# First FFN entry: the RMS row scale moves behind the gate/up matmuls, the gain becomes a per-partition column, and the opening load and issue order is rebuilt

A Trainium2 kernel in Tile, reviewed for correctness before it was run.

## The reference

~~~python
import jax, jax.numpy as jnp
from jax import lax
import numpy as np
D_MODEL = 1024
BATCH = 1
SEQ = 256
DEPTH = 2
HEAD_DIM = 64
RET_HEADS = (3 * D_MODEL // 8) // HEAD_DIM
MOBA_HEADS = (3 * D_MODEL // 8) // HEAD_DIM
CONV_GROUPS = (D_MODEL // 4) // HEAD_DIM
RET_WIDTH = RET_HEADS * HEAD_DIM
MOBA_WIDTH = MOBA_HEADS * HEAD_DIM
CONV_WIDTH = CONV_GROUPS * HEAD_DIM
MIX_WIDTH = RET_WIDTH + MOBA_WIDTH + CONV_WIDTH
IN_WIDTH = 4 * RET_WIDTH + 3 * MOBA_WIDTH + 2 * CONV_WIDTH
D_FF = ((8 * D_MODEL // 3 + 255) // 256) * 256
RET_CHUNK = 256
RET_ROT_BASE = 10000.0
MOBA_BLOCK = 256
MOBA_TOPK = 3
MOBA_QBLOCK = 128
ROPE_THETA = 500000.0
ROPE_DIMS = HEAD_DIM // 4
CONV_KERNEL = 31
FFN_RES_WEIGHT = 0.5
EPS = 1e-6
PAD_MULT = 256
kernel_name = "hybrid_retention_moba_conformer_macaron"
def rms_norm(x, g):
    xf = x.astype(jnp.float32)
    y = xf * lax.rsqrt(jnp.mean(xf * xf, -1, keepdims=True) + EPS)
    return (y * g.astype(jnp.float32)).astype(x.dtype)
def swiglu(h, wg, wu, wd):
    return (jax.nn.silu(h @ wg) * (h @ wu)) @ wd
def to_heads(t, n_heads):
    b, s, _ = t.shape
    return t.reshape(b, s, n_heads, HEAD_DIM).transpose(0, 2, 1, 3)
def from_heads(t):
    b, h, s, d = t.shape
    return t.transpose(0, 2, 1, 3).reshape(b, s, h * d)
def rotary(x, pos, inv_freq):
    half = inv_freq.shape[0]
    n_rot = 2 * half
    ang = pos.astype(jnp.float32)[:, None, :, None] * inv_freq
    cos, sin = jnp.cos(ang), jnp.sin(ang)
    xr = x[..., :n_rot].astype(jnp.float32)
    x1, x2 = xr[..., :half], xr[..., half:]
    rot = jnp.concatenate([x1 * cos - x2 * sin, x2 * cos + x1 * sin], -1).astype(x.dtype)
    return jnp.concatenate([rot, x[..., n_rot:]], -1)
def retention(q, k, v):
    b, h, s, d = q.shape
    c = RET_CHUNK
    n = s // c
    log_gamma = jnp.log1p(-jnp.exp2(-5.0 - jnp.arange(h, dtype=jnp.float32)))
    lg = log_gamma[:, None]
    qc = q.reshape(b, h, n, c, d)
    kc = (k * (d ** -0.5)).reshape(b, h, n, c, d)
    vc = v.reshape(b, h, n, c, d)
    idx = jnp.arange(c, dtype=jnp.float32)
    rel = idx[:, None] - idx[None, :]
    decay_in = jnp.where(rel >= 0, jnp.exp(lg[:, :, None] * jnp.maximum(rel, 0.0)), 0.0)
    scores = jnp.einsum('bhncd,bhnmd->bhncm', qc, kc) * decay_in[None, :, None]
    inner = jnp.einsum('bhncm,bhnme->bhnce', scores, vc)
    w_state = jnp.exp(lg * (c - 1 - idx))
    kv = jnp.einsum('bhncd,hc,bhnce->bhnde', kc, w_state, vc)
    chunk_decay = jnp.exp(log_gamma * c).astype(kv.dtype)[None, :, None, None]
    def step(state, kv_i):
        return state * chunk_decay + kv_i, state
    _, prev = lax.scan(step, jnp.zeros((b, h, d, d), kv.dtype), jnp.moveaxis(kv, 2, 0))
    prev = jnp.moveaxis(prev, 0, 2)
    w_cross = jnp.exp(lg * (idx + 1.0))
    cross = jnp.einsum('bhncd,bhnde->bhnce', qc, prev) * w_cross[None, :, None, :, None]
    return (inner + cross).reshape(b, h, s, d)
def moba_attention(q, k, v):
    b, h, s, d = q.shape
    bs = MOBA_BLOCK
    nb = s // bs
    qb = MOBA_QBLOCK
    nq = s // qb
    topk = min(MOBA_TOPK, nb)
    scale = d ** -0.5
    kb = k.reshape(b, h, nb, bs, d)
    vb = v.reshape(b, h, nb, bs, d)
    kmean = jnp.mean(kb.astype(jnp.float32), axis=3)
    b_i = jnp.arange(b)[:, None, None]
    h_i = jnp.arange(h)[None, :, None]
    klocal = jnp.arange(bs)
    def one_qblock(args):
        qblk, qi = args
        qpos = qi * qb + jnp.arange(qb)
        own = (qi * qb) // bs
        gate = jnp.einsum('bhqd,bhnd->bhqn', qblk.astype(jnp.float32), kmean)
        gate = jnp.where(jnp.arange(nb) < own, gate, -jnp.inf)
        _, sel = lax.top_k(gate, topk)
        valid = sel < own
        k_own = lax.dynamic_index_in_dim(kb, own, axis=2, keepdims=False)
        v_own = lax.dynamic_index_in_dim(vb, own, axis=2, keepdims=False)
        s_own = jnp.einsum('bhqd,bhkd->bhqk', qblk, k_own).astype(jnp.float32) * scale
        causal = (own * bs + klocal)[None, :] <= qpos[:, None]
        s_list = [jnp.where(causal, s_own, -jnp.inf)]
        for j in range(topk):
            k_j = kb[b_i, h_i, sel[..., j]]
            s_j = jnp.einsum('bhqd,bhqkd->bhqk', qblk, k_j).astype(jnp.float32) * scale
            s_list.append(jnp.where(valid[..., j, None], s_j, -jnp.inf))
        p = jax.nn.softmax(jnp.concatenate(s_list, -1), axis=-1).astype(v.dtype)
        out = jnp.einsum('bhqk,bhkd->bhqd', p[..., :bs], v_own)
        for j in range(topk):
            v_j = vb[b_i, h_i, sel[..., j]]
            out = out + jnp.einsum('bhqk,bhqkd->bhqd', p[..., (j + 1) * bs:(j + 2) * bs], v_j)
        return out
    qs = jnp.moveaxis(q.reshape(b, h, nq, qb, d), 2, 0)
    outs = lax.map(one_qblock, (qs, jnp.arange(nq)))
    return jnp.moveaxis(outs, 0, 2).reshape(b, h, s, d)
def conv_module(a, gate, w, bias, ln_g, ln_b):
    bsz, s, c = a.shape
    u = a * jax.nn.sigmoid(gate)
    y = lax.conv_general_dilated(u, w[:, None, :], window_strides=(1,), padding=[(CONV_KERNEL - 1, 0)],
                                 dimension_numbers=('NWC', 'WIO', 'NWC'), feature_group_count=c) + bias
    yg = y.reshape(bsz, s, CONV_GROUPS, c // CONV_GROUPS).astype(jnp.float32)
    mu = jnp.mean(yg, -1, keepdims=True)
    var = jnp.mean(jnp.square(yg - mu), -1, keepdims=True)
    yn = ((yg - mu) * lax.rsqrt(var + EPS)).reshape(bsz, s, c) * ln_g.astype(jnp.float32) + ln_b.astype(jnp.float32)
    return jax.nn.silu(yn).astype(a.dtype)
def setup_inputs(seed: int = 0) -> dict:
    key = jax.random.key(seed)
    ks = jax.random.split(key, 20)
    f32 = jnp.float32
    def w(k, shape, fan_in):
        return jax.random.normal(k, shape, f32) * (fan_in ** -0.5)
    def gain(k, shape):
        return 1.0 + 0.02 * jax.random.normal(k, shape, f32)
    return {
        "x": jax.random.normal(ks[0], (BATCH, SEQ, D_MODEL), f32),
        "positions": jnp.broadcast_to(jnp.arange(SEQ, dtype=jnp.int32), (BATCH, SEQ)),
        "ffn1_norm": gain(ks[1], (DEPTH, D_MODEL)),
        "ffn1_wg": w(ks[2], (DEPTH, D_MODEL, D_FF), D_MODEL),
        "ffn1_wu": w(ks[3], (DEPTH, D_MODEL, D_FF), D_MODEL),
        "ffn1_wd": w(ks[4], (DEPTH, D_FF, D_MODEL), D_FF),
        "mix_norm": gain(ks[5], (DEPTH, D_MODEL)),
        "w_in": w(ks[6], (DEPTH, D_MODEL, IN_WIDTH), D_MODEL),
        "conv_w": w(ks[7], (DEPTH, CONV_KERNEL, CONV_WIDTH), CONV_KERNEL),
        "conv_b": 0.02 * jax.random.normal(ks[8], (DEPTH, CONV_WIDTH), f32),
        "conv_ln_g": gain(ks[9], (DEPTH, CONV_WIDTH)),
        "conv_ln_b": 0.02 * jax.random.normal(ks[10], (DEPTH, CONV_WIDTH), f32),
        "w_out": w(ks[11], (DEPTH, MIX_WIDTH, D_MODEL), MIX_WIDTH),
        "ffn2_norm": gain(ks[12], (DEPTH, D_MODEL)),
        "ffn2_wg": w(ks[13], (DEPTH, D_MODEL, D_FF), D_MODEL),
        "ffn2_wu": w(ks[14], (DEPTH, D_MODEL, D_FF), D_MODEL),
        "ffn2_wd": w(ks[15], (DEPTH, D_FF, D_MODEL), D_FF),
        "final_norm": gain(ks[16], (D_MODEL,)),
    }
def reference(x, positions, ffn1_norm, ffn1_wg, ffn1_wu, ffn1_wd, mix_norm, w_in, conv_w, conv_b,
              conv_ln_g, conv_ln_b, w_out, ffn2_norm, ffn2_wg, ffn2_wu, ffn2_wd, final_norm):
    s = x.shape[1]
    s_pad = ((s + PAD_MULT - 1) // PAD_MULT) * PAD_MULT
    pad = s_pad - s
    pos = jnp.pad(positions, ((0, 0), (0, pad)))
    half_ret = HEAD_DIM // 2
    ret_inv = RET_ROT_BASE ** (-jnp.linspace(0.0, 1.0, half_ret, dtype=jnp.float32))
    half_rope = ROPE_DIMS // 2
    rope_inv = ROPE_THETA ** (-jnp.arange(half_rope, dtype=jnp.float32) / half_rope)
    sizes = [RET_WIDTH] * 4 + [MOBA_WIDTH] * 3 + [CONV_WIDTH] * 2
    cuts = [int(c) for c in np.cumsum(sizes)[:-1]]
    for l in range(DEPTH):
        h = rms_norm(x, ffn1_norm[l])
        x = x + FFN_RES_WEIGHT * swiglu(h, ffn1_wg[l], ffn1_wu[l], ffn1_wd[l])
        h = rms_norm(x, mix_norm[l])
        z = jnp.pad(h @ w_in[l], ((0, 0), (0, pad), (0, 0)))
        rq, rk, rv, rg, mq, mk, mv, ca, cg = jnp.split(z, cuts, axis=-1)
        rq = rotary(to_heads(rq, RET_HEADS), pos, ret_inv)
        rk = rotary(to_heads(rk, RET_HEADS), pos, ret_inv)
        y_ret = retention(rq, rk, to_heads(rv, RET_HEADS)).astype(jnp.float32)
        y_ret = y_ret * lax.rsqrt(jnp.mean(y_ret * y_ret, -1, keepdims=True) + EPS)
        y_ret = jax.nn.silu(rg) * from_heads(y_ret).astype(rg.dtype)
        mq = rotary(to_heads(mq, MOBA_HEADS), pos, rope_inv)
        mk = rotary(to_heads(mk, MOBA_HEADS), pos, rope_inv)
        y_moba = from_heads(moba_attention(mq, mk, to_heads(mv, MOBA_HEADS)))
        y_conv = conv_module(ca, cg, conv_w[l], conv_b[l], conv_ln_g[l], conv_ln_b[l])
        mix = jnp.concatenate([y_ret, y_moba, y_conv], axis=-1)[:, :s]
        x = x + mix @ w_out[l]
        h = rms_norm(x, ffn2_norm[l])
        x = x + FFN_RES_WEIGHT * swiglu(h, ffn2_wg[l], ffn2_wu[l], ffn2_wd[l])
    return rms_norm(x, final_norm)
_drawn_inputs = setup_inputs
def setup_inputs(seed=0):
    import zlib
    import numpy as np
    out = dict(_drawn_inputs(seed))
    spreads = {}
    factors = {'ffn1_norm': 3.894,
     'conv_b': 3.068,
     'conv_ln_g': 24.933,
     'conv_ln_b': 24.69,
     'ffn2_norm': 5.451,
     'final_norm': 8.154,
     'mix_norm': 3.595}
    for name, (base, spread) in spreads.items():
        noise = np.random.default_rng([zlib.crc32(name.encode()), seed]).standard_normal(out[name].shape)
        drawn = base * np.exp(spread * noise) if base else spread * noise
        out[name] = __import__('jax').numpy.asarray(drawn.astype(out[name].dtype))
    for name, factor in factors.items():
        out[name] = (out[name] * factor).astype(out[name].dtype)
    return out
~~~

## The kernel before

This version passed the check below.

Parts that the change does not touch are left out, as marked.

~~~python
from collections import deque
import numpy as np
from contextlib import ExitStack
import concourse.bacc as bacc
import concourse.bass as bass
import concourse.tile as tile
from concourse import mybir
from concourse.bass_utils import run_bass_kernel_spmd
F32 = mybir.dt.float32
F32R = mybir.dt.float32r
BF16 = mybir.dt.bfloat16
I32 = mybir.dt.int32
AF = mybir.ActivationFunctionType
OP = mybir.AluOpType
AX = mybir.AxisListType
PSUM = bass.MemoryType.PSUM
D = 1024
S = 256
P = 128
L = 2
KT = D // P
NT = S // P
DFF = 2816
FT = DFF // P
H = 6
HD = 64
HW = H * HD
CW = 256
TAPS = 31
EPS = 1e-6
TAIL = 4
WBUFS = 10
SHIFT = 8
RBUFS = 3
CONV_WAIT = 14
MIX_ORDER = (3, 4, 5, 0, 1, 2, 6, 7)
NCONVW = L * 2 * TAPS
OFF_B = NCONVW
OFF_G = OFF_B + 2 * L
OFF_BT = OFF_G + 2 * L
NVEC = OFF_BT + 2 * L
class Kernel:
    def __init__(self, ctx, tc, a, out):
        self.tc, self.nc, self.a, self.out = tc, tc.nc, a, out
        ep = ctx.enter_context
        self.const = ep(tc.tile_pool(name="const", bufs=1))
        self.wp = ep(tc.tile_pool(name="wp", bufs=1))
        self.act = ep(tc.tile_pool(name="act", bufs=1))
        self.small = ep(tc.tile_pool(name="small", bufs=3))
        self.ps = ep(tc.tile_pool(name="ps", bufs=1, space=PSUM))
# ... lines 51 to 56 left out
    def ordered(self, on):
        if on:
            self.region = self.tc.manual_schedule()
            self.region.__enter__()
        else:
            self.region.__exit__(None, None, None)
    def name(self, s):
        self.n += 1
        return f"{s}_{self.n}"
    def bank(self, tag, bufs):
        return self.ps.tile([P, 512], F32, tag=tag, bufs=bufs, name=self.name(tag))
    def acc(self):
        return self.bank("acc", 4)
    def mmb(self):
        return self.bank("mm", 2)
    def trb(self):
        return self.bank("tr", 2)
    def stream_setup(self):
# ... lines 75 to 77 left out
        for l in range(L):
            for f in (2 * l, None, 2 * l + 1):
# ... lines 80 to 89 left out
                for p in range(1, FT // 2):
                    u += [(a["wgb"][f, 2 * p - 2 + i], 2048) for i in range(2)]
                    if p > 1:
                        u.append((a["wd"][f, p - 2], 2048))
                u += [(a["wd"][f, i], 2048) for i in range((FT - TAIL) // 2, FT // 2)]
        self.units = u
        self.raws = []
        self.npieces = 0
        self.live = 0
        self.ready = deque()
    def fetch(self):
        i = len(self.raws)
        src, n = self.units[i]
        raw = self.wp.tile([P, 2048], F32, tag="raw", bufs=RBUFS, name=self.name("raw"))
        parts = 4 if i < 2 else 1
        w = n // parts
        for j in range(parts):
            self.nc.sync.dma_start(raw[:, j * w:(j + 1) * w], src[:, j * w:(j + 1) * w])
        self.raws.append((raw, n // 2))
    def pump(self):
        nc = self.nc
        u, i = divmod(self.npieces, 2)
        if u == len(self.units) or self.live == WBUFS:
            return False
        while len(self.raws) < min(u + RBUFS, len(self.units)):
            self.fetch()
        raw, w = self.raws[u]
        c0 = SHIFT if u in self.wide else 0
        hi, lo = [self.wp.tile([P, 1024 + 64], F32R, tag=x, bufs=WBUFS, name=self.name(x))[:, c0:c0 + w] for x in ("whi", "wlo")]
        parts = 2 if u < 2 else 1
        p = w // parts
        for j in range(parts):
            c = slice(j * p, (j + 1) * p)
            src = raw[:, i * w + j * p:i * w + (j + 1) * p]
            nc.scalar.activation(hi[:, c], src, AF.Copy)
            nc.vector.tensor_tensor(lo[:, c], src, hi[:, c].bitcast(F32), op=OP.subtract)
        self.ready.append((hi, lo))
        self.npieces += 1
        self.live += 1
        return True
    def take(self, n):
        while len(self.ready) < n:
            assert self.pump()
        return [self.ready.popleft() for _ in range(n)]
    def free(self, n=1):
        self.live -= n
    def tick(self):
        if not self.hold:
            self.pump()
        for c in list(self.chains):
            self.advance(c)
    def advance(self, c):
        if callable(c[1]):
            if not c[1]():
                return
        else:
            c[1] -= 1
            if c[1] > 0:
# ... lines 148 to 154 left out
    def spawn(self, gen):
        c = [gen, 1]
        self.chains.append(c)
        self.run_chain(c)
    def need(self, *marks):
# ... lines 160 to 162 left out
    def has(self, *marks):
        return lambda: self.done.issuperset(marks)
    def split(self, hi, lo, src):
        self.nc.scalar.activation(hi, src, AF.Copy)
        self.nc.vector.tensor_tensor(lo, src, hi.bitcast(F32), op=OP.subtract)
    def mm3(self, out, ah, al, wh, wl, start, stop):
        mm = self.nc.tensor.matmul
        mm(out, ah, wh, start=start, stop=False)
        mm(out, ah, wl, start=False, stop=False)
        mm(out, al, wh, start=False, stop=stop)
    def mm2w(self, out, wh, wl, x, start, stop):
        mm = self.nc.tensor.matmul
        mm(out, wh, x, start=start, stop=False)
        mm(out[:, :S], wl, x[:, 0], start=False, stop=stop)
    def joined(self, new, ps):
        lo, v = new(), new()
        self.nc.scalar.activation(lo, ps[:, S:], AF.Copy)
        self.nc.vector.tensor_tensor(v, lo, ps[:, :S], op=OP.add)
        return v
    def load(self, name, shape, dt=F32, eng=None):
        t = self.const.tile(list(shape), dt, tag=name, name=name)
        (eng or self.nc.sync).dma_start(t, self.a[name])
        return t
    def setup(self):
        nc, c, a = self.nc, self.const, self.a
        self.mhalf = c.tile([P, 8], F32, tag="mhalf", name="mhalf")
        nc.gpsimd.memset(self.mhalf, -0.5)
        warm = c.tile([P, 8], F32, tag="warm", name="warm")
        nc.scalar.activation(warm, self.mhalf, AF.Silu)
        self.x = [c.tile([P, D], F32, tag=f"x{t}", name=f"x{t}") for t in range(NT)]
        for t in range(NT):
            for h in range(2):
                n = slice(h * 512, (h + 1) * 512)
                nc.sync.dma_start(self.x[t][:, n], a["x"][t][:, n])
        self.row = self.act.tile([P, D + 8], F32, tag="g", bufs=1, name="row")[0:1, :D]
        nc.scalar.dma_start(self.row, a["fgain"][0:1])
        self.ident = self.load("ident", (P, P), eng=nc.scalar)
    def start(self, st):
        nc, mm = self.nc, self.nc.tensor.matmul
        n = [st.state(t) for t in range(NT)]
        hT = st.hT
        n[0]["xr"] = n[0]["tile"]()
        sqs = [self.act.tile([P, 512], BF16, tag="sq", bufs=1, name=self.name("sq"))]
        z = self.scratch(BF16)
        ones = self.scratch()
        nc.vector.memset(z, 1.0)
        nc.vector.memset(ones[0:1, :P], 1.0)
        idle = self.mmb()
        def spin(n):
            for _ in range(n):
                mm(idle, z[:, :P], z, start=True, stop=True)
        spin(4)
        g = [self.acc() for _ in range(2)]
        for h in range(2):
            mm(g[h], ones[0:1, :P], self.row[:, h * 512:(h + 1) * 512], start=True, stop=True)
        spin(1)
        while len(self.raws) < RBUFS:
            self.fetch()
        def stats(t):
            n[t]["ss"] = ss = self.small.tile([P, 2], F32, tag="ss", name=self.name("ss"))
            e = self.small.tile([P, 1], F32, tag="e", name=self.name("e"))
            n[t]["r"] = r = self.small.tile([P, 1], F32, tag="r", name=self.name("r"))
            for h in range(2):
                sq = sqs.pop() if sqs else self.act.tile([P, 512], BF16, tag="sq", bufs=1, name=self.name("sq"))
                nc.scalar.activation(sq, self.x[t][:, h * 512:(h + 1) * 512], AF.Square, scale=1.0 / 32.0, accum_out=ss[:, h:h + 1])
            nc.gpsimd.tensor_scalar(e, ss[:, 0:1], EPS, None, op0=OP.add)
            nc.gpsimd.tensor_tensor(e, ss[:, 1:2], e, op=OP.add)
            nc.gpsimd.tensor_tensor(r, e, self.mhalf[:, :1], op=OP.pow)
        def rows(t, h):
            if (t, h) == (1, 0):
                n[t]["xr"] = n[t]["tile"]()
            c = slice(h * 512, (h + 1) * 512)
            nc.vector.scalar_tensor_tensor(n[t]["xr"][:, c], self.x[t][:, c], n[t]["r"], g[h], op0=OP.mult, op1=OP.mult)
        def turn(t, h):
            ps = n[t][h] = self.trb()
            for j in range(4):
                k = 4 * h + j
                nc.tensor.transpose(ps[:, j * P:(j + 1) * P], n[t]["xr"][:, k * P:(k + 1) * P], self.ident)
        def part(t, h):
            sl = (slice(None), slice(4 * h, 4 * h + 4), slice(t * P, (t + 1) * P))
            return hT[0][sl], hT[1][sl], n[t][h].rearrange("p (k s) -> p k s", k=4)
        def hT_hi(t, h):
            hi, lo, ps = part(t, h)
            nc.scalar.activation(hi, ps, AF.Copy)
        def hT_lo(t, h):
            hi, lo, ps = part(t, h)
            nc.vector.tensor_tensor(lo, ps, hi.bitcast(F32), op=OP.subtract)
        w = []
        for i in range(4):
            c0 = SHIFT
            w.append([self.wp.tile([P, 1024 + 64], F32R, tag=x, bufs=WBUFS, name=self.name(x))[:, c0:c0 + 1024] for x in ("whi", "wlo")])
        self.npieces += 4
        self.live += 4
        def weight(k):
            c = slice(k % 2 * 512, k % 2 * 512 + 512)
            hi, lo = w[k // 2]
            return hi[:, c], lo[:, c], self.raws[k // 4][0][:, k % 4 * 512:k % 4 * 512 + 512]
        def w_hi(k):
            hi, lo, raw = weight(k)
            nc.scalar.activation(hi, raw, AF.Copy)
        def w_lo(k):
            hi, lo, raw = weight(k)
            nc.vector.tensor_tensor(lo, raw, hi.bitcast(F32), op=OP.subtract)
        ps = [None, self.mmb()]
        ps[0] = idle
        def prod(t, k, a, b):
            ts = slice(t * P, (t + 1) * P)
            first, last = (k, a, b) == (0, 0, 0), (k, b) == (KT - 1, 1)
            mm(ps[t], hT[a][:, k, ts], weight(k)[b], start=first, stop=last)
        stats(0)
        stats(1)
        rows(0, 0)
        rows(0, 1)
        turn(0, 0)
        turn(0, 1)
        w_hi(0)
        hT_hi(0, 0)
        rows(1, 0)
        hT_lo(0, 0)
        w_hi(1)
        w_hi(2)
        hT_hi(0, 1)
        rows(1, 1)
        hT_lo(0, 1)
        for k in (0, 1):
            prod(0, k, 0, 0)
        for k in (0, 1):
            prod(0, k, 1, 0)
        turn(1, 0)
        w_hi(3)
        hT_hi(1, 0)
        w_lo(0)
        hT_lo(1, 0)
        for k in (2, 3):
            prod(0, k, 0, 0)
            prod(0, k, 1, 0)
        turn(1, 1)
        w_hi(4)
        w_hi(5)
        hT_hi(1, 1)
        w_lo(1)
        w_lo(2)
        hT_lo(1, 1)
        w_hi(6)
        w_hi(7)
        for k in range(3, KT):
            w_lo(k)
        for k in range(4):
            for a in range(2):
                prod(1, k, a, 0)
        for t in range(NT):
            for k in range(4, KT):
                for a in range(2):
                    prod(t, k, a, 0)
        self.first = ps, lambda t: [prod(t, k, 0, 1) for k in range(KT)]
    def held(self, tile, after):
        v = tile[:, 0:1]
        self.nc.gpsimd.tensor_copy(v if tile.dtype == F32 else v.bitcast(F32), after[:, 0:1].bitcast(F32))
    def setup_late(self, after):
        def late(tile, src):
            self.held(tile, after)
            self.nc.sync.dma_start(tile, src)
        c = self.const
        for n, shape, dt in (("pos", (P, NT), I32), ("inv", (P, 40), F32), ("vec", (P, NVEC), F32), ("decay", (P, H * 2 * P), F32)):
            t = c.tile(list(shape), dt, tag=n, name=n)
            late(t, self.a[n])
            setattr(self, n, t)
        self.mask16 = c.tile([P, 2 * P], BF16, tag="mask16", name="mask16")
        self.nc.vector.memset(self.mask16[:, 0:P], 0.0)
        with self.tc.tile_pool(name="masks", bufs=1) as w:
            mask = w.tile([P, P], F32, tag="mask", name="mask")
            late(mask, self.a["mask"])
            self.nc.vector.tensor_copy(self.mask16[:, P:], mask)
        self.ident16 = c.tile([P, P], BF16, tag="ident16", name="ident16")
        self.nc.vector.tensor_copy(self.ident16, self.ident)
    def tables(self):
        nc, c = self.nc, self.const
        n40 = NT * 40
        with self.tc.tile_pool(name="trig", bufs=1) as w:
            def tl(s):
                return w.tile([P, n40], F32, tag=s, name=s)
            posf = w.tile([P, NT], F32, tag="posf", name="posf")
            nc.vector.tensor_copy(posf, self.pos)
            ang = tl("ang")
            for t in range(NT):
                nc.vector.tensor_scalar(ang[:, t * 40:(t + 1) * 40], self.inv, posf[:, t:t + 1], None, op0=OP.mult)
            parts = []
            rest = 2.0 * np.pi
            rest_lo = 2.4492935982947064e-16
            for _ in range(5):
                m, e = np.frexp(rest)
                p = float(np.ldexp(np.floor(m * 4096.0), e - 12))
                parts.append(p)
                rest = rest - p
                if len(parts) == 4:
                    rest += rest_lo
            r = ang
            for it in range(2):
                q = tl(f"q{it}")
                nc.vector.tensor_scalar(q, r, float(1.0 / (2.0 * np.pi)), None, op0=OP.mult)
                nf = tl(f"n{it}")
                if it == 0:
                    ni = w.tile([P, n40], I32, tag="ni", name="ni")
# ... lines 366 to 369 left out
                    na, nb, ncc = tl("na"), tl("nb"), tl("ncc")
                    nc.vector.tensor_scalar(na, nf, m24, m24, op0=OP.add, op1=OP.subtract)
                    nc.vector.tensor_tensor(ncc, nf, na, op=OP.subtract)
                    nc.vector.tensor_scalar(nb, ncc, m12, m12, op0=OP.add, op1=OP.subtract)
                    nc.vector.tensor_tensor(ncc, ncc, nb, op=OP.subtract)
                    ns = (na, nb, ncc)
                else:
                    m0 = float(1.5 * 2.0 ** 23)
                    nc.vector.tensor_scalar(nf, q, m0, m0, op0=OP.add, op1=OP.subtract)
                    ns = (nf,)
                for i, p in enumerate(parts):
                    for j, k in enumerate(ns):
                        r2 = w.tile([P, n40], F32, tag="r", bufs=2, name=self.name("r"))
                        nc.vector.scalar_tensor_tensor(r2, k, -p, r, op0=OP.mult, op1=OP.add)
                        r = r2
                        yield 1
            lim = 3.1415925
            nc.vector.tensor_scalar(r, r, lim, -lim, op0=OP.min, op1=OP.max)
            sn, hs = tl("sn"), tl("hs")
            nc.scalar.activation(sn, r, AF.Sin)
            nc.scalar.activation(hs, r, AF.Sin, scale=0.5)
            cs = tl("cs")
            nc.vector.tensor_tensor(cs, hs, hs, op=OP.mult)
            nc.vector.tensor_scalar(cs, cs, -2.0, 1.0, op0=OP.mult, op1=OP.add)
            sn = sn.rearrange("p (t f) -> p t f", t=NT)
            cs = cs.rearrange("p (t f) -> p t f", t=NT)
            self.rc = c.tile([P, NT, 2, 32], F32, tag="rc", name="rc")
            self.rs = c.tile([P, NT, 2, 32], F32, tag="rs", name="rs")
            self.pc = c.tile([P, NT, 2, 8], F32, tag="pc", name="pc")
            self.pn = c.tile([P, NT, 2, 8], F32, tag="pn", name="pn")
            yield 1
            for tc_, ts_, lo, hi in ((self.rc, self.rs, 0, 32), (self.pc, self.pn, 32, 40)):
                for i in range(2):
                    nc.gpsimd.tensor_copy(tc_[:, :, i, :], cs[:, :, lo:hi])
                nc.gpsimd.tensor_scalar(ts_[:, :, 0, :], sn[:, :, lo:hi], -1.0, None, op0=OP.mult)
                nc.gpsimd.tensor_copy(ts_[:, :, 1, :], sn[:, :, lo:hi])
        self.done.add("tables")
    def rstd(self, ss, n):
        nc = self.nc
        m = self.small.tile([P, 8], F32, tag="ms", name=self.name("ms"))
        nc.gpsimd.tensor_scalar(m[:, :n], ss, EPS, None, op0=OP.add)
        r = self.small.tile([P, 8], F32, tag="rstd", name=self.name("rstd"))
        nc.gpsimd.tensor_tensor(r[:, :n], m[:, :n], self.mhalf[:, :n], op=OP.pow)
        return r
    def norm_half(self, t, h, g, n):
        nc = self.nc
        if h == 0:
            n["xr"] = n["tile"]()
            n["ss"] = self.small.tile([P, 2], F32, tag="ss", name=self.name("ss"))
            n["e"] = self.small.tile([P, 1], F32, tag="e", name=self.name("e"))
            n["r"] = self.small.tile([P, 1], F32, tag="r", name=self.name("r"))
        c = slice(h * 512, (h + 1) * 512)
        x, ss, e = self.x[t][:, c], n["ss"], n["e"]
        sq = self.act.tile([P, 512], BF16, tag="sq", bufs=1, name=self.name("sq"))
        nc.scalar.activation(sq, x, AF.Square, scale=1.0 / 32.0, accum_out=ss[:, h:h + 1])
        nc.vector.tensor_tensor(n["xr"][:, c], x, g[:, c], op=OP.mult)
        if h == 0:
            nc.gpsimd.tensor_scalar(e, ss[:, 0:1], EPS, None, op0=OP.add)
        else:
            nc.gpsimd.tensor_tensor(e, ss[:, 1:2], e, op=OP.add)
            nc.gpsimd.tensor_tensor(n["r"], e, self.mhalf[:, :1], op=OP.pow)
    def norm_scale(self, h, n):
        c = slice(h * 512, (h + 1) * 512)
        self.nc.vector.tensor_scalar(n["xr"][:, c], n["xr"][:, c], n["r"], None, op0=OP.mult)
    def norm_T(self, t, h, n, hT):
        ps = self.trb()
        for j in range(4):
            k = 4 * h + j
            self.nc.tensor.transpose(ps[:, j * P:(j + 1) * P], n["xr"][:, k * P:(k + 1) * P], self.ident)
        sl = (slice(None), slice(4 * h, 4 * h + 4), slice(t * P, (t + 1) * P))
        self.split(hT[0][sl], hT[1][sl], ps.rearrange("p (k s) -> p k s", k=4))
    def gain(self, src, eng=None, parts=1, after=None):
        g = self.act.tile([P, D + 8], F32, tag="g", bufs=1, name=self.name("g"))[:, :D]
        if after is not None:
            self.held(g, after)
        w = D // parts
        for i in range(parts):
            ap = bass.AP(tensor=src.tensor, offset=src.offset + i * w, ap=[[0, P], [1, w]])
            (eng or self.nc.scalar).dma_start(g[:, i * w:(i + 1) * w], ap)
        return g
    def new_hT(self):
        both = self.act.tile([P, KT, 2, S], F32R, tag="hT", bufs=2, name=self.name("hT"))
        return both[:, :, 0], both[:, :, 1], both
    def scratch(self, dt=F32):
        return self.act.tile([P, 512], dt, tag="hf", bufs=TAIL + 4, name=self.name("hf"))
    def projA(self, ps, t, hT, pieces, n, free):
        kk = KT // len(pieces)
        ts = slice(t * P, (t + 1) * P)
        for i, (wh, wl) in enumerate(pieces):
            wh = wh.rearrange("p (k n) -> p k n", k=kk)
            wl = wl.rearrange("p (k n) -> p k n", k=kk)
            for j in range(kk):
                k = i * kk + j
                self.mm3(ps[:, :n], hT[0][:, k, ts], hT[1][:, k, ts], wh[:, j], wl[:, j], k == 0, k == KT - 1)
            if free:
                self.free()
            self.tick()
    def ffn(self, f, cur, nxt):
        nc = self.nc
        hT = cur.hT
        ys = [[self.acc() for _ in range(2)] for _ in range(NT)]
        with self.tc.tile_pool(name=f"ffn{f}", bufs=1) as fp:
            hf = {}
            def new_hf(j):
                both = self.scratch(F32R)
                hf[j] = (both[:, :S], both[:, S:])
                return hf[j]
            def new_sh():
                return [fp.tile([P, 256], F32, tag=x, bufs=2, name=self.name(x)) for x in "sh"]
            def gated(t, ps, pt):
                s, h = new_sh()
                nc.scalar.activation(s, ps[:, 0:256], AF.Silu)
                nc.vector.tensor_tensor(h, s, ps[:, 256:512], op=OP.mult)
                yield 3
                for j in range(2):
                    nc.tensor.transpose(pt[:, j * S + t * P:j * S + (t + 1) * P], h[:, j * P:(j + 1) * P], self.ident)
                if t == 1:
                    for j in range(2):
                        self.split(*new_hf(j), pt[:, j * S:(j + 1) * S])
                    self.done.add(f"pair{f}")
            def first_pair():
                w = self.take(4)
                pt = self.trb()
                for t in range(NT):
                    self.need(cur.mark(t))
                    ps = self.mmb()
                    self.projA(ps, t, hT, w, 512, t == 1)
                    self.spawn(gated(t, ps, pt))
            def begun_pair():
                ps, rest = self.first
                pt = self.trb()
                for t in range(NT):
                    rest(t)
                    self.tick()
                    self.spawn(gated(t, ps[t], pt))
                self.free(4)
                self.tick()
            def single(j):
                s, h = new_sh()
                for gu, bank in enumerate((self.mmb, self.trb)):
                    ps = bank()
                    (w,) = self.take(1)
                    wh, wl = [x.rearrange("p (k n) -> p k n", k=KT) for x in w]
                    for k in range(KT):
                        self.mm2w(ps, wh[:, k], wl[:, k], hT[2][:, k], k == 0, k == KT - 1)
                        if k == 3:
                            self.tick()
                    self.free()
                    v = self.joined(lambda: fp.tile([P, S], F32, tag="part", bufs=4, name=self.name("part")), ps)
                    if gu == 0:
                        nc.scalar.activation(s, v, AF.Silu)
                    else:
                        nc.vector.tensor_tensor(h, s, v, op=OP.mult)
                        self.split(*new_hf(j), h)
                    self.tick()
            def down(j, t, w, halves=(0, 1)):
                hi, lo = hf[j]
                ts = slice(t * P, (t + 1) * P)
                wh, wl = w
                first, last = j == 0, j == FT - 1
                mm = nc.tensor.matmul
                for h in halves:
                    n = slice(h * 512, (h + 1) * 512)
                    mm(ys[t][h], hi[:, ts], wh[:, n], start=first, stop=False)
                    mm(ys[t][h], hi[:, ts], wl[:, n], start=False, stop=False)
                for h in halves:
                    n = slice(h * 512, (h + 1) * 512)
                    mm(ys[t][h], lo[:, ts], wh[:, n], start=False, stop=last)
            if f == 0:
                begun_pair()
            else:
                first_pair()
            self.ordered(False)
# ... lines 543 to 562 left out
            tail = self.take(TAIL)
            self.ordered(True)
            for t in range(NT):
                for h in range(2):
# ... lines 567 to 569 left out
                    xs = self.x[t][:, h * 512:(h + 1) * 512]
                    nc.vector.scalar_tensor_tensor(xs, ys[t][h], 0.5, xs, op0=OP.mult, op1=OP.add)
                    nxt.half(t, h)
            self.free(TAIL)
    def mix(self, l, cur, nxt):
        nc, a = self.nc, self.a
        hT = cur.hT
        mT = self.new_hT()
        with self.tc.tile_pool(name=f"mix{l}", bufs=1) as mp:
            def tl(tag, shape, bufs=1):
                return mp.tile(shape, F32, tag=tag, bufs=bufs, name=self.name(tag))
            def chunk(w, t, free):
                ps = self.mmb()
                self.projA(ps, t, hT, w, HW, free)
                return ps[:, :HW]
            def heads(x):
                return x.rearrange("p (h d) -> p h d", h=H)
            def transposed(z, dst, t):
                ps = self.trb()
                for j in range(3):
                    nc.tensor.transpose(ps[:, j * P:(j + 1) * P], z[:, j * P:(j + 1) * P], self.ident)
                nc.scalar.activation(dst[:, :, t * P:(t + 1) * P], ps[:, :HW].rearrange("p (k s) -> p k s", k=3), AF.Copy)
            def rope(ps, t, dst, scale, mark):
                z = tl("w", [P, HW], 5)
                nc.scalar.activation(z, ps, AF.Copy, scale=scale)
                zr = heads(z)[:, :, 0:16]
                sw = zr.rearrange("p h (i f) -> p h i f", i=2)[:, :, ::-1, :]
                t1, t2 = tl("r1", [P, H, 16], 2), tl("r2", [P, H, 16], 2)
                cb = self.pc[:, t].rearrange("p i f -> p (i f)")[:, None, :].to_broadcast([P, H, 16])
                sb = self.pn[:, t][:, None].to_broadcast([P, H, 2, 8])
                nc.gpsimd.tensor_tensor(t1, zr, cb, op=OP.mult)
                nc.gpsimd.tensor_tensor(t2.rearrange("p h (i f) -> p h i f", i=2), sw, sb, op=OP.mult)
                nc.gpsimd.tensor_tensor(zr, t1, t2, op=OP.add)
                yield 4
                transposed(z, dst, t)
                self.done.add(f"{mark}{t}{l}")
            def rot(ps, t, dst, mark):
                z, t2 = tl("w", [P, HW], 5), tl("w", [P, HW], 5)
                cb = self.rc[:, t].rearrange("p i f -> p (i f)")[:, None, :].to_broadcast([P, H, HD])
                sb = self.rs[:, t][:, None].to_broadcast([P, H, 2, 32])
                v4 = heads(ps).rearrange("p h (i f) -> p h i f", i=2)
                nc.vector.tensor_tensor(heads(z), heads(ps), cb, op=OP.mult)
                nc.vector.tensor_tensor(heads(t2).rearrange("p h (i f) -> p h i f", i=2), v4[:, :, ::-1, :], sb, op=OP.mult)
                nc.gpsimd.tensor_tensor(z, z, t2, op=OP.add)
                yield 6
                transposed(z, dst, t)
                self.done.add(f"{mark}{t}{l}")
            def values(tag, ps):
                v = tl(tag, [P, HW], 2)
                nc.scalar.activation(v, ps, AF.Copy)
                return v
            def groups(t):
                return [(0, 3)] if t == 0 else [(0, 2), (4, 1)]
            def hs(x, h, lo, hi):
                b = (h % 2) * HD
                return x[b:b + HD, h // 2, lo:hi]
            def moba_group(t, g0, nh, po, sums):
                nk = t + 1
                n = nk * P
                nb = nh * nk
                banks = [self.acc()[:, :nb * P].rearrange("p (h k) -> p h k", h=nh) for _ in range(2)]
                mask = self.mask16[:, 2 * P - n:][:, None, :].to_broadcast([P, nh, n])
                for sc in banks:
                    nc.tensor.matmul(sc, self.ident16, mask, start=True, stop=False)
# ... lines 634 to 638 left out
                for sc in banks:
                    nm = self.small.tile([P, 4], F32, tag="nm", name=self.name("nm"))
# ... lines 641 to 668 left out
            def moba(t):
                yield self.has(*[f"{x}{i}{l}" for x in ("mq", "mk") for i in range(t + 1)])
                po = self.acc()
                sums = self.small.tile([P, 8], F32, tag="sm", name=self.name("sm"))
# ... lines 673 to 676 left out
                rc = self.small.tile([P, 8], F32, tag="rc", name=self.name("rc"))
# ... lines 678 to 716 left out
            def ret(t):
# ... lines 718 to 725 left out
                ss = self.small.tile([P, 8], F32, tag="ss6", name=self.name("ss6"))
# ... lines 727 to 757 left out
            def conv():
# ... lines 759 to 774 left out
                G = 8
                pg = ps.rearrange("p (g c) -> p g c", g=G)
                sm = self.small.tile([P, 8], F32, tag="cs", name=self.name("cs"))
                nc.vector.tensor_reduce(sm, pg, axis=AX.X, op=OP.add)
                mu = self.small.tile([P, 8], F32, tag="cm", name=self.name("cm"))
# ... lines 780 to 786 left out
                vr = self.small.tile([P, 8], F32, tag="cv", name=self.name("cv"))
# ... lines 788 to 859 left out
            def resid(t, h):
                xs = self.x[t][:, h * 512:(h + 1) * 512]
                nc.vector.tensor_tensor(xs, xs, ys[t][h], op=OP.add)
                nxt.half(t, h)
            def outs(t, part):
                for i in part:
                    outp(t, i)
# ... lines 867 to 875 left out
            outs(0, range(6, 8))
            self.ordered(True)
            resid(0, 0)
            resid(0, 1)
# ... lines 880 to 888 left out
    def run(self):
        a = self.a
        steps = []
        for l in range(L):
            steps += [Into(self, a["fgain"][2 * l], 5, 3),
                      Into(self, a["mgain"][l], 5, 6),
                      Into(self, a["fgain"][2 * l + 1], 3, 3)]
        steps.append(Final(self, a["lgain"][0]))
        self.ordered(True)
        self.setup()
        self.start(steps[0])
# ... lines 900 to 905 left out
class Into:
# ... lines 907 to 912 left out
    def state(self, t):
        k = self.k
        if t == 0:
            self.hT = k.new_hT()
        return {"tile": lambda: k.act.tile([P, D + 120], F32, tag="xr", bufs=1, name=k.name("xr"))[:, :D]}
    def half(self, t, h):
# ... lines 919 to 930 left out
    def rest(self, t, n):
        w = self.wait[t]
        if t == 1:
            yield 3
            self.k.hold = False
            w -= 3
        if w:
            yield w
        self.k.norm_T(t, 0, n, self.hT)
        yield 1
        self.k.norm_T(t, 1, n, self.hT)
        self.k.done.add(self.mark(t))
class Final(Into):
    def __init__(self, k, src):
        super().__init__(k, src, 1, 1)
    def state(self, t):
        k = self.k
        if t == 0:
            self.y = k.act.tile([P, NT, D], F32, tag="hT", bufs=2, name=k.name("y"))
        return {"tile": lambda: self.y[:, t]}
    def finish(self, t, n):
        k = self.k
        k.norm_scale(0, n)
        c = slice(512, 1024)
        k.nc.scalar.activation(n["xr"][:, c], n["xr"][:, c], AF.Copy, scale=n["r"])
        k.nc.sync.dma_start(k.out[t][:, 0:512], n["xr"][:, 0:512])
        k.nc.scalar.dma_start(k.out[t][:, c], n["xr"][:, c])
def _consts():
    f = np.float32
# ... lines 960 to 970 left out
    mask = np.where(np.arange(P)[None, :] <= np.arange(P)[:, None], 0.0, -1e30).astype(f)
    return {"inv": inv, "decay": dec.reshape(P, -1), "mask": mask, "ident": np.eye(P, dtype=f)}
def _layout(i):
    A = lambda n: np.asarray(i[n])
    o = dict(_consts())
    o["x"] = A("x").reshape(NT, P, D)
    o["pos"] = np.ascontiguousarray(A("positions").reshape(NT, P).T)
    ffn = [(A(f"ffn{n}_wg")[l], A(f"ffn{n}_wu")[l], A(f"ffn{n}_wd")[l], A(f"ffn{n}_norm")[l]) for l in range(L) for n in (1, 2)]
    wga, wgb, wd = [], [], []
    for wg, wu, wdn, _ in ffn:
        gu = np.stack([wg.reshape(KT, P, DFF), wu.reshape(KT, P, DFF)], 2)
        first = gu[..., :256].transpose(1, 0, 2, 3).reshape(P, 2, 2048)
        wga.append(first.transpose(1, 0, 2))
        rest = gu[..., 256:].reshape(KT, P, 2, FT - 2, P)
        wgb.append(rest.transpose(3, 1, 2, 0, 4).reshape(FT - 2, P, 2048))
        wd.append(wdn.reshape(FT // 2, 2, P, D).transpose(0, 2, 1, 3).reshape(FT // 2, P, 2048))
    o["wga"], o["wgb"], o["wd"] = np.stack(wga), np.stack(wgb), np.stack(wd)
    o["fgain"] = np.stack([f[3] for f in ffn])
    o["mgain"] = A("mix_norm")
    o["lgain"] = A("final_norm").reshape(1, D)
    win = A("w_in")
    names = {"rq": 0, "rk": HW, "rv": 2 * HW, "rg": 3 * HW, "mq": 4 * HW, "mk": 5 * HW, "mv": 6 * HW}
    order = ["mq", "mk", "mv", "rq", "rk", "rv", "rg"]
    cols = [win[:, :, names[n]:names[n] + HW].reshape(L, 2, 4, P, HW).transpose(0, 1, 3, 2, 4).reshape(L, 2, P, 4 * HW) for n in order]
    o["win"] = np.stack(cols, 1)
    cv = win[:, :, 7 * HW:].reshape(L, KT, P, 2, CW)[:, :, :, ::-1].transpose(0, 3, 2, 1, 4).reshape(L, 2, P, 2048)
    o["wcv"] = cv
    wo = A("w_out").reshape(L, KT, P, D)[:, list(MIX_ORDER)]
    o["wout"] = wo.reshape(L, 4, 2, P, D).transpose(0, 1, 3, 2, 4).reshape(L, 4, P, 2048)
    cw = A("conv_w").transpose(0, 2, 1).reshape(L, 2, P, TAPS).transpose(2, 0, 1, 3).reshape(P, NCONVW)
    v = [cw] + [A(n).reshape(L, 2, P).transpose(2, 0, 1).reshape(P, 2 * L) for n in ("conv_b", "conv_ln_g", "conv_ln_b")]
    o["vec"] = np.concatenate(v, 1)
    return {k: np.ascontiguousarray(v) for k, v in o.items()}
def kernel(**inputs):
    arrays = _layout(inputs)
    nc = bacc.Bacc("TRN2", target_bir_lowering=False, num_devices=1, dynamic_dma_scratch_size=1024)
    aps = {n: nc.dram_tensor(f"in_{n}", v.shape, mybir.dt.from_np(v.dtype), kind="ExternalInput").ap() for n, v in arrays.items()}
    out = nc.dram_tensor("out_y", (NT, P, D), F32, kind="ExternalOutput").ap()
# ... lines 1009 to 1011 left out
    r = run_bass_kernel_spmd(nc, [{f"in_{n}": v for n, v in arrays.items()}], core_ids=[0])
    return r.results[0]["out_y"].reshape(1, S, D)
~~~

## The change

The change lets the first FFN begin its matmuls before the RMS statistics exist. Raw `x` is transposed, the gain is applied as a `[P, 1]` scalar while the transposed halves are split into high and low parts, and the row factor `r` is applied to the products instead. The token-major first pair takes `r` as a per-partition scalar; the feature-major singles multiply by a transposed broadcast kept in `rows[:, :S]`. The second half of `x` is loaded after the first weight unit, and the products are interleaved with the arriving pieces to keep the tensor engine fed.

~~~diff
--- before.py
+++ after.py
@@ -104,8 +104,10 @@
         parts = 4 if i < 2 else 1
         w = n // parts
         for j in range(parts):
             self.nc.sync.dma_start(raw[:, j * w:(j + 1) * w], src[:, j * w:(j + 1) * w])
+        if i == 0:
+            self.load_x(1)
         self.raws.append((raw, n // 2))
     def pump(self):
         nc = self.nc
         u, i = divmod(self.npieces, 2)
@@ -189,65 +191,60 @@
         nc.gpsimd.memset(self.mhalf, -0.5)
         warm = c.tile([P, 8], F32, tag="warm", name="warm")
         nc.scalar.activation(warm, self.mhalf, AF.Silu)
         self.x = [c.tile([P, D], F32, tag=f"x{t}", name=f"x{t}") for t in range(NT)]
+        self.load_x(0)
+        self.ident = self.load("ident", (P, P), eng=nc.scalar)
+        self.gcol = self.act.tile([P, D + 8], F32, tag="g", bufs=1, name="gcol")[:, :KT]
+        nc.scalar.dma_start(self.gcol, a["gcol"])
+    def load_x(self, h):
         for t in range(NT):
-            for h in range(2):
-                n = slice(h * 512, (h + 1) * 512)
-                nc.sync.dma_start(self.x[t][:, n], a["x"][t][:, n])
-        self.row = self.act.tile([P, D + 8], F32, tag="g", bufs=1, name="row")[0:1, :D]
-        nc.scalar.dma_start(self.row, a["fgain"][0:1])
-        self.ident = self.load("ident", (P, P), eng=nc.scalar)
+            n = slice(h * 512, (h + 1) * 512)
+            self.nc.sync.dma_start(self.x[t][:, n], self.a["x"][t][:, n])
     def start(self, st):
         nc, mm = self.nc, self.nc.tensor.matmul
         n = [st.state(t) for t in range(NT)]
         hT = st.hT
-        n[0]["xr"] = n[0]["tile"]()
+        self.rows = rows = n[0]["tile"]()
         sqs = [self.act.tile([P, 512], BF16, tag="sq", bufs=1, name=self.name("sq"))]
         z = self.scratch(BF16)
-        ones = self.scratch()
         nc.vector.memset(z, 1.0)
-        nc.vector.memset(ones[0:1, :P], 1.0)
         idle = self.mmb()
+        trs, ss, self.r = {}, [], []
         def spin(n):
             for _ in range(n):
                 mm(idle, z[:, :P], z, start=True, stop=True)
-        spin(4)
-        g = [self.acc() for _ in range(2)]
-        for h in range(2):
-            mm(g[h], ones[0:1, :P], self.row[:, h * 512:(h + 1) * 512], start=True, stop=True)
-        spin(1)
         while len(self.raws) < RBUFS:
             self.fetch()
-        def stats(t):
-            n[t]["ss"] = ss = self.small.tile([P, 2], F32, tag="ss", name=self.name("ss"))
+        def square(t, h):
+            if h == 0:
+                ss.append(self.small.tile([P, 2], F32, tag="ss", name=self.name("ss")))
+            sq = sqs.pop() if sqs else self.act.tile([P, 512], BF16, tag="sq", bufs=1, name=self.name("sq"))
+            nc.scalar.activation(sq, self.x[t][:, h * 512:(h + 1) * 512], AF.Square, scale=1.0 / 32.0, accum_out=ss[t][:, h:h + 1])
+        def rms(t):
             e = self.small.tile([P, 1], F32, tag="e", name=self.name("e"))
-            n[t]["r"] = r = self.small.tile([P, 1], F32, tag="r", name=self.name("r"))
-            for h in range(2):
-                sq = sqs.pop() if sqs else self.act.tile([P, 512], BF16, tag="sq", bufs=1, name=self.name("sq"))
-                nc.scalar.activation(sq, self.x[t][:, h * 512:(h + 1) * 512], AF.Square, scale=1.0 / 32.0, accum_out=ss[:, h:h + 1])
-            nc.gpsimd.tensor_scalar(e, ss[:, 0:1], EPS, None, op0=OP.add)
-            nc.gpsimd.tensor_tensor(e, ss[:, 1:2], e, op=OP.add)
+            r = self.small.tile([P, 1], F32, tag="r", name=self.name("r"))
+            nc.gpsimd.tensor_scalar(e, ss[t][:, 0:1], EPS, None, op0=OP.add)
+            nc.gpsimd.tensor_tensor(e, ss[t][:, 1:2], e, op=OP.add)
             nc.gpsimd.tensor_tensor(r, e, self.mhalf[:, :1], op=OP.pow)
-        def rows(t, h):
-            if (t, h) == (1, 0):
-                n[t]["xr"] = n[t]["tile"]()
-            c = slice(h * 512, (h + 1) * 512)
-            nc.vector.scalar_tensor_tensor(n[t]["xr"][:, c], self.x[t][:, c], n[t]["r"], g[h], op0=OP.mult, op1=OP.mult)
+            nc.vector.tensor_copy(rows[:, S + t * P:S + (t + 1) * P], r.to_broadcast([P, P]))
+            self.r.append(r)
         def turn(t, h):
-            ps = n[t][h] = self.trb()
+            ps = trs[t, h] = self.trb()
             for j in range(4):
                 k = 4 * h + j
-                nc.tensor.transpose(ps[:, j * P:(j + 1) * P], n[t]["xr"][:, k * P:(k + 1) * P], self.ident)
-        def part(t, h):
-            sl = (slice(None), slice(4 * h, 4 * h + 4), slice(t * P, (t + 1) * P))
-            return hT[0][sl], hT[1][sl], n[t][h].rearrange("p (k s) -> p k s", k=4)
+                nc.tensor.transpose(ps[:, j * P:(j + 1) * P], self.x[t][:, k * P:(k + 1) * P], self.ident)
+        def parts(t, h):
+            for j in range(4):
+                k = 4 * h + j
+                ts = slice(t * P, (t + 1) * P)
+                yield hT[0][:, k, ts], hT[1][:, k, ts], trs[t, h][:, j * P:(j + 1) * P], self.gcol[:, k:k + 1]
         def hT_hi(t, h):
-            hi, lo, ps = part(t, h)
-            nc.scalar.activation(hi, ps, AF.Copy)
+            for hi, lo, ps, g in parts(t, h):
+                nc.scalar.activation(hi, ps, AF.Copy, scale=g)
         def hT_lo(t, h):
-            hi, lo, ps = part(t, h)
-            nc.vector.tensor_tensor(lo, ps, hi.bitcast(F32), op=OP.subtract)
+            for hi, lo, ps, g in parts(t, h):
+                nc.vector.scalar_tensor_tensor(lo, ps, g, hi.bitcast(F32), op0=OP.mult, op1=OP.subtract)
         w = []
         for i in range(4):
             c0 = SHIFT
             w.append([self.wp.tile([P, 1024 + 64], F32R, tag=x, bufs=WBUFS, name=self.name(x))[:, c0:c0 + 1024] for x in ("whi", "wlo")])
@@ -268,54 +265,68 @@
         def prod(t, k, a, b):
             ts = slice(t * P, (t + 1) * P)
             first, last = (k, a, b) == (0, 0, 0), (k, b) == (KT - 1, 1)
             mm(ps[t], hT[a][:, k, ts], weight(k)[b], start=first, stop=last)
-        stats(0)
-        stats(1)
-        rows(0, 0)
-        rows(0, 1)
+        def ab(t, k):
+            prod(t, k, 0, 0)
+            prod(t, k, 1, 0)
+        spin(6)
+        square(0, 0)
         turn(0, 0)
+        turn(1, 0)
+        hT_hi(0, 0)
+        hT_lo(0, 0)
+        w_hi(0)
+        w_lo(0)
+        hT_hi(1, 0)
+        hT_lo(1, 0)
+        for k in range(1, 4):
+            w_hi(k)
+            w_lo(k)
+        square(1, 0)
+        spin(2)
+        ab(0, 0)
+        prod(1, 0, 0, 0)
+        prod(0, 0, 0, 1)
+        ab(0, 1)
+        prod(1, 0, 1, 0)
+        ab(1, 1)
+        for t in range(NT):
+            ab(t, 2)
         turn(0, 1)
-        w_hi(0)
-        hT_hi(0, 0)
-        rows(1, 0)
-        hT_lo(0, 0)
-        w_hi(1)
-        w_hi(2)
+        ab(0, 3)
+        turn(1, 1)
+        ab(1, 3)
         hT_hi(0, 1)
-        rows(1, 1)
         hT_lo(0, 1)
-        for k in (0, 1):
-            prod(0, k, 0, 0)
-        for k in (0, 1):
-            prod(0, k, 1, 0)
-        turn(1, 0)
-        w_hi(3)
-        hT_hi(1, 0)
-        w_lo(0)
-        hT_lo(1, 0)
-        for k in (2, 3):
-            prod(0, k, 0, 0)
-            prod(0, k, 1, 0)
-        turn(1, 1)
         w_hi(4)
-        w_hi(5)
+        w_lo(4)
         hT_hi(1, 1)
-        w_lo(1)
-        w_lo(2)
         hT_lo(1, 1)
-        w_hi(6)
-        w_hi(7)
-        for k in range(3, KT):
+        for k in range(5, KT):
+            w_hi(k)
             w_lo(k)
-        for k in range(4):
-            for a in range(2):
-                prod(1, k, a, 0)
         for t in range(NT):
-            for k in range(4, KT):
-                for a in range(2):
-                    prod(t, k, a, 0)
-        self.first = ps, lambda t: [prod(t, k, 0, 1) for k in range(KT)]
+            square(t, 1)
+            rms(t)
+        prod(1, 0, 0, 1)
+        for k in range(1, 4):
+            for t in range(NT):
+                prod(t, k, 0, 1)
+        for t in range(NT):
+            ab(t, 4)
+        for k in range(4, KT - 1):
+            for t in range(NT):
+                ab(t, k + 1)
+            for t in range(NT):
+                prod(t, k, 0, 1)
+        self.first = ps, lambda t: prod(t, KT - 1, 0, 1)
+    def spread(self):
+        ps = self.trb()
+        for t in range(NT):
+            ts = slice(t * P, (t + 1) * P)
+            self.nc.tensor.transpose(ps[:, ts], self.rows[:, S + t * P:S + (t + 1) * P], self.ident)
+        self.nc.scalar.activation(self.rows[:, :S], ps[:, :S], AF.Copy)
     def held(self, tile, after):
         v = tile[:, 0:1]
         self.nc.gpsimd.tensor_copy(v if tile.dtype == F32 else v.bitcast(F32), after[:, 0:1].bitcast(F32))
     def setup_late(self, after):
@@ -477,10 +488,14 @@
             def new_sh():
                 return [fp.tile([P, 256], F32, tag=x, bufs=2, name=self.name(x)) for x in "sh"]
             def gated(t, ps, pt):
                 s, h = new_sh()
-                nc.scalar.activation(s, ps[:, 0:256], AF.Silu)
-                nc.vector.tensor_tensor(h, s, ps[:, 256:512], op=OP.mult)
+                if f == 0:
+                    nc.scalar.activation(s, ps[:, 0:256], AF.Silu, scale=self.r[t])
+                    nc.vector.scalar_tensor_tensor(h, ps[:, 256:512], self.r[t], s, op0=OP.mult, op1=OP.mult)
+                else:
+                    nc.scalar.activation(s, ps[:, 0:256], AF.Silu)
+                    nc.vector.tensor_tensor(h, s, ps[:, 256:512], op=OP.mult)
                 yield 3
                 for j in range(2):
                     nc.tensor.transpose(pt[:, j * S + t * P:j * S + (t + 1) * P], h[:, j * P:(j + 1) * P], self.ident)
                 if t == 1:
@@ -497,12 +512,14 @@
                     self.spawn(gated(t, ps, pt))
             def begun_pair():
                 ps, rest = self.first
                 pt = self.trb()
+                self.pump()
                 for t in range(NT):
                     rest(t)
                     self.tick()
                     self.spawn(gated(t, ps[t], pt))
+                self.spread()
                 self.free(4)
                 self.tick()
             def single(j):
                 s, h = new_sh()
@@ -515,8 +532,10 @@
                         if k == 3:
                             self.tick()
                     self.free()
                     v = self.joined(lambda: fp.tile([P, S], F32, tag="part", bufs=4, name=self.name("part")), ps)
+                    if f == 0:
+                        nc.vector.tensor_tensor(v, v, self.rows[:, :S], op=OP.mult)
                     if gu == 0:
                         nc.scalar.activation(s, v, AF.Silu)
                     else:
                         nc.vector.tensor_tensor(h, s, v, op=OP.mult)
@@ -985,8 +1004,9 @@
         wgb.append(rest.transpose(3, 1, 2, 0, 4).reshape(FT - 2, P, 2048))
         wd.append(wdn.reshape(FT // 2, 2, P, D).transpose(0, 2, 1, 3).reshape(FT // 2, P, 2048))
     o["wga"], o["wgb"], o["wd"] = np.stack(wga), np.stack(wgb), np.stack(wd)
     o["fgain"] = np.stack([f[3] for f in ffn])
+    o["gcol"] = o["fgain"][0].reshape(KT, P).T
     o["mgain"] = A("mix_norm")
     o["lgain"] = A("final_norm").reshape(1, D)
     win = A("w_in")
     names = {"rq": 0, "rk": HW, "rv": 2 * HW, "rg": 3 * HW, "mq": 4 * HW, "mk": 5 * HW, "mv": 6 * HW}
~~~

## The check

The check is the build for the chip, then a run in the instruction-level simulator with its race detector on. The run must end, and the outputs must be finite and agree with the reference within bounds. The ways it can end:

A. it passes
B. a data race: two accesses to the same memory (SBUF, PSUM or DRAM) that nothing orders, a PSUM bank conflict among them
C. a semaphore race: a wait that different increments can meet, or an increment or clear that is not ordered with a wait and can change what the wait sees
D. deadlock or hang: instructions wait on each other for ever, whether the build finds the cycle, the simulator stops, or the run times out
E. NaN or inf turns up in an output or on the way
F. wrong values: finite, but they differ from the reference by more than the check allows
G. a read of memory that was never written or still holds another tile's data, or an access out of bounds
H. the build refuses the kernel: no space, an operand or instruction that the hardware rules do not allow, or a check of the builder such as low-precision accumulation
I. the chip stops the program with an error

## The review, before the run

**Algebra.** `gcol` is `fgain[0].reshape(KT, P).T`, so `gcol[p, k]` is the gain of feature `k*P+p`. That is the partition layout of the transposed block `k`. The high part is `Copy(ps * g)` and the low part is `ps * g - hi`, so the sum is x·g. `gated` computes `Silu(r*ps_g)` and `(ps_u * r) * s` with tokens on partitions, which fits a `[P, 1]` `r`. `single` multiplies `v` by `rows[:, :S]` before both the Silu and the product, so gate and up are each scaled once. The later FFNs keep the old path.

**`spread`.** `rows[:, S + t*P ...]` holds `r[p]` in every column, and its transpose holds `r` along the free axis in every partition. Columns 256–511 are written by `rms`. Columns 0–255 are written by the ACT copy before any `single` is emitted. Columns 512–1023 are never read.

**Product coverage.** Each token tile needs 8 × {(0,0), (1,0), (0,1)} = 24 products.
- For t=0, `ab(0, 0..7)` gives 16, explicit (0,1) terms give k=0..6, and `rest` gives k=7.
- For t=1, k=0 is split into `prod(1,0,0,0)`, `prod(1,0,1,0)` and `prod(1,0,0,1)`; the other k follow the loops. Both tiles reach 24 with no repeats.
- The start flag is on (0,0,0), which comes first in each bank. All `spin` writes to `idle`, including `spin(2)`, precede `ab(0, 0)`, which clears them. The stop flag is on (7,0,1), issued last by `rest`.

**Program order.** Every `weight(k)` and `hT` operand is emitted before its reader. `turn(0, 1)` needs the second half of `x`, whose DMA comes from `if i == 0: self.load_x(1)`; the fetch loop runs before any turn. With each engine in code order, no instruction waits on a later one.

**Slots.**
- `tr` has two buffers. The four turns alternate, and the third's slot is freed by `hT_hi(0,0)` and `hT_lo(0,0)`. `pt` is created before the bank of `spread` but first written later: `yield 3` puts its first transpose in the first `single`. So `spread` takes the bank of `trs[0,1]` and `pt` the bank of `trs[1,1]`. `pt` is drained before the next `trb` write.
- `xr` has one buffer. `rows` stays live through the last `single`; the next `xr` write is in `nxt.half`, after all singles.
- `g` has one buffer; the last reader of `gcol` is `hT_lo(1,1)`.
- `ss`, `e` and `r` use two of three buffers. `sq` is used serially on ACT.
- Weight pieces: `live` goes 4, 5 (new `pump`), 6, 7, then 3 after `free(4)`, then 4. That stays below `WBUFS = 10`. That pump fetches raws 3 and 4 into the slots of raws 0 and 1, whose readers are already emitted.

**PSUM sharing, the place that deserves the least trust.** `hT_hi` is now four ACT reads of one bank and `hT_lo` four DVE reads of it. The data dependence orders only matching quarters, so `lo` of quarter 0 could meet `hi` of quarters 1–3. The Trainium skill (PSUM — Partial Sum Buffer) says that two engines reading one bank and quadrant collide. The framework serializes a same-bank pair of two engines within one tensor, so the first DVE read waits for the last ACT read. `spread` uses its own bank, and the DVE read in `gated` depends on `s`.

**Operand rules.** Each new `scalar_tensor_tensor` has one PSUM tensor input, one SBUF input and an fp32 `[P, 1]` scalar, all starting at partition 0. `Copy` with a pointer scale already appears in `Final.finish`, and the Trainium skill (ScalarE: Activation LUTs) allows per-partition scales for any function. `r.to_broadcast([P, P])` is called on a tile itself; tiles already take view methods such as `rearrange`, so refusal is unlikely.

**Numerics.** Moving a positive row factor of about 1 past a linear map keeps the relative error of the high/low split. Each partial statistic has its own `ss` column, so the interleaved ACT work does not disturb it.

**Leftovers.** The visible code holds no other use of `self.row`. The two freed `acc` banks only relax pressure.

Chances: A 0.88, B 0.03, C 0.01, D 0.02, E 0.01, F 0.02, G 0.01, H 0.02, I 0.00.

Forecast: A

## The result

The version passed the check. It also gave the right result on a Trainium2 chip.

## Which parts matter

Each of these was run through the same check:

- the change without its part at lines 108 to 108 (from `self.raws.append((raw, n // 2))`) of the kernel before: produced NaN or inf ("NonfiniteError: tr_23_173 has 16384 nan elements, 100%")

## Why

**The split load of `x`.** This is the one part that a run isolates. For `x`, `setup` now calls only `self.load_x(0)`, which fills columns 0–511 of each `x` tile. Columns 512–1023 arrive only through `if i == 0:` / `self.load_x(1)` in `fetch`.

The loop `while len(self.raws) < RBUFS:` runs in `start` before any `turn`, so that DMA is issued before the first reader, and the tile's dependence tracking makes the reader wait. With these lines left out, the run produced NaN: "tr_23_173 has 16384 nan elements, 100%". 16384 is 128 × 128, one transpose block in a bank of tag `tr`. In code order the first transposes that read the unloaded half are those of `turn(0, 1)`. In the simulator, memory never written holds NaN, and here the fault shows in the transposed bank.

**Two engines on one transpose bank.** `hT_hi` makes four ACT reads of a bank, and `hT_lo` four DVE reads. Data dependence through `hi` alone would let the DVE read of quarter 0 meet the ACT reads of later quarters. Accesses by two engines to one bank of one tile are serialised, so they do not overlap. The race detector reported nothing.

**Gain and split.** `hi` is `ps` times the gain, written to an `F32R` tile. `lo` is `op0=OP.mult, op1=OP.subtract` over the same `ps`, the same `g` and the stored `hi`. Any rounding of `hi` is therefore taken up by `lo`, as far as the format of `lo` allows. Leaving the gain out of `hT_lo` would give `ps - hi` and wrong values (not run).

**The row factor, applied once on each path.** The token-major pair uses `scale=self.r[t]` for the gate and `self.r[t]` as the scalar for the up product, with tokens on partitions. The feature-major singles multiply `v` by `self.rows[:, :S]`. `spread` transposes a block whose every column is `r`, which gives `r` along the free axis in every partition. The `f == 0` guards keep the other FFNs, whose `hT` is already normalised, from being scaled again.

**Accumulation.** Each token tile gets 24 products:
- 16 come from `ab` for k = 0–7; for tile 1 at k = 0 the two are issued singly;
- 7 are (0, 1) terms for k = 0–6;
- the last comes from `rest`.

In each bank the product (0, 0, 0) comes first and carries the start flag. `spin(2)` writes the bank of tile 0 before `ab(0, 0)`. A spin placed after it would overwrite a live partial sum (not run).

**Slots.**
- `rows` holds the only `xr` buffer until the last `single`; the next `xr` tile belongs to the following norm.
- The added `pump` fetches raws 3 and 4 into the buffers of raws 0 and 1, whose readers `w_hi` and `w_lo` are all emitted in `start`.
- The two `tr` buffers suffice for `spread` and `pt`. After its spawn with `yield 3`, the chain of t = 1 sees the tick after `free(4)`, the tick at `k == 3` of the first gate product, and the tick closing that half. `pt` is thus emptied in code before the first up product asks for a `tr` bank.

**Not settled.** No run leaves out `spread`, the early `pump` or the per-quarter split, so their accounts rest on the code. The body of `run_chain` and the loop over the singles are not printed. Nothing shown measures speed.

## On a chip

The right result on a Trainium2 chip is reported above. What a simulator pass leaves open here is real timing on the transpose banks, which ACT and DVE both read: the Trainium skill (PSUM — Partial Sum Buffer) says that colliding readers mostly get wrong data, so the serialised order of `hT_hi` and `hT_lo` has to hold on silicon. Nothing shown repeats the chip run or gives its timing.

## The review in hindsight

The forecast was right. Two steps decided it. The review paired the missing half of `x` with `if i == 0: self.load_x(1)` and noted that "the fetch loop runs before any turn". The run without those lines confirms that the result depends on this load. It also asked whether quarter-wise reads of one bank could collide, and closed that with the rule that accesses by two engines to one bank of one tile are serialised.

Two places were closed less firmly than they read. "`pt` is drained before the next `trb` write" was stated without counting the ticks; the count is short and bears it out as far as the printed code shows. The `to_broadcast` call on a whole tile was accepted by analogy with other view methods, and only the build settled it.

## What to carry to other kernels

When a load is split and one half moves into another routine, find the call that issues each half and check that it comes before the first reader; the run without the moved half turned a whole transpose block to NaN. When one wide read of a PSUM bank becomes several reads by two engines, ask what orders the pairs that share no data, because two engines on one bank and quadrant at the same time collide even at disjoint columns. When a scale moves past a matmul, follow it along every consumer and check that it is applied once on each, before any nonlinear step.
